# A change to a kernel

A Trainium2 kernel in raw Bass. Each change is traced through the code before it is run; then its result is given, and at the end why.

## The inputs

From the reference program:

~~~python
D_MODEL = 1024
BATCH = 1
SEQ = 512
DEPTH = 1
N_META = 16
BLOCK = 128
LEAD = BLOCK
FOX_HD = 64
FOX_HEADS = D_MODEL // FOX_HD
FOX_W = FOX_HEADS * FOX_HD
RET_HEADS = 4
RET_DK = D_MODEL // (2 * RET_HEADS)
RET_DV = 2 * RET_DK
RET_QK = RET_HEADS * RET_DK
RET_V = RET_HEADS * RET_DV
D_FF = ((8 * D_MODEL // 3 + 127) // 128) * 128
IN_SIZES = (FOX_W, FOX_W, FOX_W, FOX_HEADS, RET_QK, RET_QK, RET_V, RET_V, D_MODEL, D_MODEL)
N_IN = sum(IN_SIZES)
IN_SPLITS = [int(s) for s in np.cumsum(IN_SIZES)[:-1]]
EPS = 1e-6
GN_EPS = 1e-5
ROPE_BASE = 10000.0
FORGET_BIAS_INIT = 3.0
NEG = -1e30
_first_inputs = first_inputs
_narrow_inputs = first_inputs
CHUNK = 64
EPS_2 = 1e-5
N_BRANCH = 2
GMLP_BLOCK = 128
GMLP_WIDTH = 1024
GMLP_GROUPS = 8
GMLP_GDIM = GMLP_WIDTH // GMLP_GROUPS
SSM_INNER = 2 * D_MODEL
SSM_HEAD_DIM = 64
SSM_HEADS = SSM_INNER // SSM_HEAD_DIM
SSM_GROUPS = 4
SSM_HPG = SSM_HEADS // SSM_GROUPS
SSM_STATE = 128
SSM_CONV = 4
SSM_CHUNK = CHUNK
def setup_inputs(seed=0):
    out = dict(first_inputs(seed))
    for name, value in second_inputs(seed + 1).items():
        if name != "x":
            out[name + "_2"] = value
    for name, value in third_inputs(seed + 2).items():
        if name != "x":
            out[name + "_3"] = value
    return out
def setup_inputs(seed=0):
    import zlib
    import numpy as np
    out = dict(_drawn_inputs(seed))
    spreads = {}
    factors = {}
    for name, (base, spread) in spreads.items():
        noise = np.random.default_rng([zlib.crc32(name.encode()), seed]).standard_normal(out[name].shape)
        drawn = base * np.exp(spread * noise) if base else spread * noise
        out[name] = jnp.asarray(drawn.astype(out[name].dtype))
    for name, factor in factors.items():
        out[name] = (out[name] * factor).astype(out[name].dtype)
    return out
~~~

## The kernel

This version passes the check below. Parts that the changes do not touch are left out, as marked.

~~~python
from contextlib import ExitStack
import numpy as np
import concourse.bass as bass
from concourse import mybir
F32 = mybir.dt.float32
ALU = mybir.AluOpType
ACT = mybir.ActivationFunctionType
AX = mybir.AxisListType
P = 128
T = 512
META = 16
TM = T + META
HALF = TM // 2
NT = T // P
D = 1024
KD = D // P
# ... lines 17 to 29 left out
def cols(buf, start, width, rows=P, row0=0):
# ... lines 31 to 55 left out
    def wait(self, n=None):
        self.eng.wait_ge(*self.sem(self.n if n is None else n))
class Product:
    def __init__(self, stream, weights, kt, slots, columns, width, ksplit=1, depth=None):
        self.stream, self.kt, self.slots, self.columns, self.width, self.ksplit = stream, kt, slots, columns, width, ksplit
# ... lines 61 to 73 left out
    def slot(self, u):
        s = self.slot_of(u)
        return self.stream.ring[:, s * SLOT:s * SLOT + self.kt * self.width].rearrange("p (k n) -> p k n", n=self.width)
# ... lines 77 to 81 left out
        kt = min(self.kt, self.depth - k0)
        for c0, width, column in self.columns(k // self.ksplit):
# ... lines 84 to 93 left out
    def wait_full(self, pe, k):
        s = self.slot_of(k % WEIGHT_SLOTS)
        pe.wait_ge(self.stream.full[s], self.loads[s] + (k // WEIGHT_SLOTS + 1) * 16 * self.parts)
    def done(self, group):
        return self.stream.used, self.first + (group + 1) * self.ksplit
# ... lines 99 to 111 left out
        self.plans = []
        self.at = 0
    def run(self, eng, plan, ahead=True):
# ... lines 115 to 122 left out
class Kernel:
    def __init__(self, nc, ctx):
        self.nc, self.ctx = nc, ctx
        self.sems = Semaphores(nc, ctx, 146)
        self.own_act, self.own_dve, self.own_pool = (Own(ctx.enter_context(nc.semaphore(f"own_{name}"))) for name in ("act", "dve", "pool"))
        self.stream = WeightStream(nc, ctx)
        self.ps = ctx.enter_context(nc.psum_tensor("psum", [P, 8 * T], F32))
        self.ident, self.ones, self.head_ones, self.causal = (self.sb(ctx, name, P) for name in ("identity", "ones", "head_ones", "causal_mask"))
# ... lines 131 to 137 left out
    def bank(self, b, width=T, rows=P, at=0):
        return self.ps[0:rows, b * T + at:b * T + at + width]
    def wide(self, b, width, rows=P):
        return self.bank(b, rows=rows) if width == T else self.ps[0:rows, b * T:(b + 2) * T].rearrange("p (h n) -> p h n", n=T)[:, :, 0:HALF]
    def sb(self, ctx, name, width, rows=P):
        return ctx.enter_context(self.nc.sbuf_tensor(name, [rows, width], F32))
# ... lines 144 to 146 left out
    def __init__(self, K, X, U, gain, eps, made, width=T, bank=6):
        self.K, self.X, self.U, self.gain, self.eps, self.made, self.width, self.first_bank = K, X, U, gain, eps, made, width, bank
# ... lines 149 to 174 left out
        act.activation(self.u(c), self.x(c), ACT.Copy, scale=self.gain(c)).then_inc(self.unscaled.h, 1)
# ... lines 176 to 195 left out
        K, own = self.K, self.K.own_act.of(act)
        r = self.r() if self.width == T else split(self.r())
        act.wait_ge(*self.summed(1))
        own(act.activation(r, K.wide(self.first_bank, self.width), ACT.Ln, scale=1.0 / D, bias=K.eps[self.eps][:, :]))
# ... lines 200 to 214 left out
        act.activation(self.u(c), self.x(c), ACT.Copy, scale=self.gain(c)).then_inc(self.unscaled.h, 1)
# ... lines 216 to 235 left out
class DoubleNorm(ScaledNorm):
# ... lines 237 to 251 left out
        K = self.K
# ... lines 253 to 262 left out
        act.activation(self.u(c), self.x(c), ACT.Copy, scale=self.K.gains[:, c:c + 1]).then_inc(self.unscaled.h, 1)
# ... lines 264 to 275 left out
    def late_sum_pe(self, pe):
        for c in (KD - 2, KD - 1):
            pe.wait_ge(*self.squared(c + 1))
            first = self.sum_of(pe, 6, self.square(c), start=False, stop=c == KD - 1)
            second = self.sum_of(pe, 7, self.second_square(c), start=False, stop=c == KD - 1)
        first.then_inc(self.summed.h, 1)
        second.then_inc(self.summed.h, 1)
    def root_act(self, act):
        K, own, r, second = self.K, self.K.own_act.of(act), self.first_r, self.second_r
        act.wait_ge(*self.summed(1))
        own(act.activation(r, K.bank(6), ACT.Ln, scale=1.0 / D, bias=K.eps[self.eps][:, :]))
        own.wait()
        act.activation(second, r, ACT.Exp, scale=-1.0).then_inc(self.rooted.h, 1)
# ... lines 289 to 291 left out
        own(act.activation(second, second, ACT.Ln, scale=1.0 / D, bias=K.eps[self.second_eps][:, :]))
        own.wait()
        act.activation(second, second, ACT.Exp, scale=-0.5).then_inc(self.rooted.h, 1)
    def scale_dve(self, dve, done):
        K, own, first, second = self.K, self.K.own_dve.of(dve), self.first_r, self.second_r
# ... lines 297 to 306 left out
class FeedForward:
    BANK = {1: 6, 2: 0, 6: 1, 3: 2, 4: 3, 5: 4, 7: 5}
    UP_ORDER, DOWN_ORDER = (1, 2, 3, 6, 5, 7, 4), (1, 2, 6, 5, 7, 3, 4)
    def __init__(self, K, X, U, up, down, norm, width=T, conv=None, out=None):
        self.K, self.X, self.U, self.up, self.down, self.norm, self.width, self.conv, self.out = K, X, U, up, down, norm, width, conv, out
# ... lines 312 to 316 left out
        self.one, self.three, self.five, self.copied = (take(self.jobs) for _ in range(4))
# ... lines 318 to 324 left out
    def work(self, at, width=None):
        return self.K.work[:, at:at + (self.H if width is None else width)]
    def hidden(self, a, part=None):
        at = a * self.width
# ... lines 329 to 340 left out
        at = self.BANK[m] * T
# ... lines 342 to 348 left out
        K = self.K
# ... lines 350 to 366 left out
        K, own = self.K, self.K.own_pool.of(pool)
        n, pairs = self.weights_of(plan, k)
        at = plan.slot_of(k) * SLOT
# ... lines 370 to 406 left out
        K, norm, up = self.K, self.norm, self.up
# ... lines 408 to 425 left out
        K, up = self.K, plan is self.up
# ... lines 427 to 456 left out
        elif m in (2, 6):
            pe.wait_ge(*self.read_three(j))
        elif m in (5, 7):
# ... lines 460 to 467 left out
        kt, part = {1: (0, 0), 2: (1, 0), 3: (1, 1), 7: (0, 1)}[m]
# ... lines 469 to 480 left out
        kt, half = {1: (0, 0), 2: (1, 0), 3: (1, 1), 7: (0, 1)}[m]
# ... lines 482 to 515 left out
    def silu_act(self, act, g):
        gate = self.acc(0) if self.conv else self.work(self.c_at(g), self.width)
# ... lines 518 to 546 left out
        K, norm = self.K, self.norm
# ... lines 548 to 591 left out
        K, own = self.K, self.K.own_dve.of(dve)
# ... lines 593 to 600 left out
        before = [own(dve.tensor_scalar(acc[ct], raw[ct], weight[ct][0], vector(K, name_b)(channel[ct]), ALU.mult, ALU.add))
                  for ct in range(2)]
# ... lines 603 to 617 left out
        own, at, up = self.K.own_dve.of(dve), 2 * c * TM, self.up.groups
# ... lines 619 to 635 left out
        self.buf, self.width, self.top = buf, width, 0
    def put(self, width):
        at = self.top
        self.top += width
        assert self.top <= self.width, (self.top, self.width)
        return at
    def __call__(self, at, width, rows=slice(0, P)):
        return self.buf[rows, at:at + width]
    def blocks(self, at, count, stride, width, rows=slice(0, P)):
# ... lines 645 to 648 left out
    def two(self, first, second, count, stride, width, rows=slice(0, P)):
        return self.strided(first, (stride, count), (second - first, 2), (1, width), rows=rows)
def by(ap, n):
    return ap.rearrange("p (x n) -> p x n", n=n)
# ... lines 653 to 661 left out
        self.buf, self.pitch, self.start, self.stride, self.work, self.sums = buf, pitch, start, stride, work, sums
    def tile(self, c, part):
        at = self.start + c * self.stride + part * self.H
# ... lines 665 to 668 left out
        at = self.sums(i, p)
# ... lines 670 to 673 left out
        kt, part = {1: (0, 0), 2: (1, 0), 3: (1, 1), 7: (0, 1)}[m]
# ... lines 675 to 692 left out
class Sevens:
# ... lines 694 to 696 left out
    def __init__(self, K, plans, banks, sums_at, parts_at, made=None, after=None, by_token=()):
        self.K, self.banks, self.sums_at, self.parts_at, self.made = K, banks, sums_at, parts_at, made
        self.after, self.by_token = after, by_token
# ... lines 700 to 703 left out
        self.one, self.copied, self.three, self.read_three, self.five, self.read_five = (take(n) for _ in range(6))
# ... lines 705 to 707 left out
    def job(self, plan, c=0):
        return self.jobs.index((plan, c))
    def slot(self, plan, k):
        return self.slots.index((plan, k))
# ... lines 712 to 717 left out
    def bank(self, x):
        return by(self.K.bank(self.banks[x]), self.H)
# ... lines 720 to 725 left out
        plan, k = self.slots[n]
        return self.K.stream.used, plan.first + (2 * k + 2 if plan in self.by_token else k + 1)
    def sums_pool(self, pool, n, before_last=lambda: None):
        K, own = self.K, self.K.own_pool.of(pool)
        plan, k = self.slots[n]
        if plan in self.by_token:
            self.token_sums_pool(pool, n)
            return self.last_token_sums_pool(pool, n)
        at, pairs = plan.slot_of(k) * SLOT, plan.kt // 2
# ... lines 735 to 748 left out
        plan, k = self.slots[n]
# ... lines 750 to 756 left out
        plan, k = self.slots[n]
# ... lines 758 to 770 left out
        return sum(plan in self.by_token for plan, _ in self.slots[:n])
# ... lines 772 to 776 left out
        i, kt = {1: (0, 0), 2: (0, 1), 4: (1, 1), 7: (1, 0)}[m]
        return plan.slot((2 * k + i) % WEIGHT_SLOTS)[:, 2 * p + kt, 0:256]
    def token_job_pe(self, pe, j, source, ready):
        plan, c = self.jobs[j]
# ... lines 781 to 803 left out
        i, kt = {1: (0, 0), 2: (0, 1), 4: (1, 1), 7: (1, 0)}[m]
        return plan.slot(k % WEIGHT_SLOTS)[:, 2 * p + kt, i * P:(i + 1) * P]
    def job_pe(self, pe, j, source, ready, by_pair=False):
        K = self.K
        plan, c = self.jobs[j]
        if plan in self.by_token:
# ... lines 810 to 840 left out
    def done(self, j):
        plan, c = self.jobs[j]
        if plan in self.by_token:
            return plan.done(c) if c % 2 else self.halfway(c // 2 + 1)
        return plan.done(c)
# ... lines 846 to 919 left out
HALF_BANK = 256
# ... lines 921 to 926 left out
class FirstMixer:
    def __init__(self, K, d, tables, X, U, plans, scratch, norm):
        self.K, self.d, self.tables, self.X, self.U, self.plans, self.scratch, self.norm = K, d, tables, X, U, plans, scratch, norm
        self.V = lambda name: vector(K, name)
# ... lines 931 to 936 left out
        work, at = K.work, lambda start: lambda i, p: start + i * 2 * T + p * HALF_BANK
# ... lines 938 to 945 left out
        A = self.A = Arena(self.K.work, WORK)
# ... lines 947 to 954 left out
        self.km, self.sums, self.cm = A.put(FOX_PAIRS * 2 * META), A.put(TM), A.put(FOX_HEADS * META)
# ... lines 956 to 963 left out
        self.fz, self.fm, self.fa, self.one, self.cmask = (self.rv + i * TM for i in range(5))
# ... lines 965 to 976 left out
    def take_signals(self):
        K = self.K
        self.s = {name: K.sems.take(n) for name, n in dict(
# ... lines 980 to 982 left out
            k_done=4, squared=12, summed=12, rooted=12, tile_read=12, km_ready=16, u_ready=1, vm_made=2, vm_read=2,
# ... lines 984 to 987 left out
            k_turned=4, k_scaled=4, ret_scored=4, decayed=4, qx_ready=4, states=4, stated=4, ret_out=4, deviated=4, rooted_ret=4,
# ... lines 989 to 1029 left out
    def weights(self, sp, name):
        self.K.stream.run(sp, self.plans[name])
# ... lines 1032 to 1278 left out
    def weigh_heads_pe(self, pe, first):
# ... lines 1280 to 1284 left out
        for u in (first, first + 2):
            i = self.units()[u][2]
            for t in range(i + 1):
                for h in range(2):
                    last = pe.matmul(self.pair_bank(pair)[half(h), i * P:(i + 1) * P], A(self.v + t * D + (2 * pair + h) * 64, 64),
                                     A(self.pts[(u + h) % 4] + t * P, P), start=u % PAIR_UNITS == 0 and t == 0, stop=False,
                                     skip_group_check=True)
# ... lines 1292 to 1517 left out
    def scalar(self, act):
        K, A, S, V = self.K, self.A, self.s, self.V
# ... lines 1520 to 1643 left out
    def retention_act(self, act):
        K, A, S, V = self.K, self.A, self.s, self.V
# ... lines 1646 to 1661 left out
    def late_side_act(self, act, ends, slot):
        A, S, V, D = self.A, self.s, self.V, self.side
# ... lines 1664 to 1683 left out
    def vector(self, dve):
        K, A, S, V = self.K, self.A, self.s, self.V
# ... lines 1686 to 1854 left out
    def retention_dve(self, dve, own):
        K, A, S, V = self.K, self.A, self.s, self.V
# ... lines 1857 to 1860 left out
        for h in range(RET_HEADS):
# ... lines 1862 to 1868 left out
            for c in range(1, NT):
                own.wait()
                step = dve.scalar_tensor_tensor(out=R[c], in0=R[c - 1], scalar=A(self.zeta + RET_HEADS + h, 1),
# ... lines 1872 to 1905 left out
    def late_side_dve(self, dve, own, ends, slot):
        S, D = self.s, self.side
# ... lines 1908 to 1927 left out
    def outputs_dve(self, dve, own):
        A, S, D = self.A, self.s, self.outs
        dve.wait_ge(*S["ret_out"](RET_HEADS))
        dve.wait_ge(*S["gb_open"](8))
        D = self.side
# ... lines 1933 to 1959 left out
class SecondMixer:
# ... lines 1961 to 2052 left out
    def weights(self, sp, name):
        self.K.stream.run(sp, self.plans[name])
# ... lines 2055 to 2065 left out
    def done(self, place):
        name, c, plan = self.channel(place)
        return plan.done(c // 2) if c % 2 else self.s["first"](place // 2 + 1)
# ... lines 2069 to 2348 left out
    def scalar(self, act):
        K, A, S, V = self.K, self.A, self.s, self.V
# ... lines 2351 to 2387 left out
        D = self.dense
# ... lines 2389 to 2421 left out
    def gate_act(self, act, j, at, bias, name):
        plan, c = self.dense.jobs[j]
        act.wait_ge(*self.dense.read_all(j + 1))
        for t in (2 * c, 2 * c + 1):
            gate = self.A(at + t * T, T)
# ... lines 2427 to 2437 left out
    def begin_act(self, act, j):
        S = self.s
        act.wait_ge(*self.side.read_all(j + 1))
        for i in range(2):
            t = 2 * j + i
            act.activation(self.A(self.xs + t * T, T), self.raw(i), ACT.Identity, scale=self.V("ssm_conv_w_2")(3 * 24 + t),
                           bias=self.V("ssm_conv_b_2")(t)).then_inc(S["begun"].h, 1)
# ... lines 2445 to 2455 left out
    def gelu_act(self, act, j):
# ... lines 2457 to 2459 left out
        gate = A(at, 2 * T) if j < 4 else A.strided(at, (2 * D, 2), (1, T))
# ... lines 2461 to 2519 left out
    def vector(self, dve):
        K, A, S, V = self.K, self.A, self.s, self.V
# ... lines 2522 to 2646 left out
    def taps_dve(self, dve, own, j):
        for i in range(2):
# ... lines 2649 to 2651 left out
            for n in range(1, 4):
                step = dve.scalar_tensor_tensor(out=x[:, n:T], in0=raw[:, 0:T - n], scalar=self.V("ssm_conv_w_2")((3 - n) * 24 + t), in1=x[:, n:T],
# ... lines 2654 to 2659 left out
    def times_dve(self, dve, own):
# ... lines 2661 to 2664 left out
        dve.wait_ge(*self.plans["dt"].done(0))
# ... lines 2666 to 2692 left out
    def convolve_dve(self, dve, own, place):
# ... lines 2694 to 2696 left out
        dve.wait_ge(*self.done(place))
        own(dve.tensor_scalar(acc, bank, tap[0], self.V("ssm_conv_b_2")(t), ALU.mult, ALU.add))
        for n in range(1, 4):
            own.wait()
            step = dve.scalar_tensor_tensor(out=acc[:, n:T], in0=bank[:, 0:T - n], scalar=tap[n], in1=acc[:, n:T], op0=ALU.mult, op1=ALU.add)
# ... lines 2702 to 2760 left out
    def normalize_dve(self, dve, own, g):
# ... lines 2762 to 2769 left out
        dve.tensor_tensor(vn, vn, self.every_block(self.bias, g), ALU.add).then_inc(S["normed"].h, 1)
# ... lines 2771 to 2790 left out
NSA_HEADS = 8
NSA_GROUPS = 2
CMP_BLOCK = 32
CMP_STRIDE = 16
CMP = (T - CMP_BLOCK) // CMP_STRIDE + 1
CW = 32
BUCKETS = 32
BIAS_W = T
# ... lines 2799 to 2801 left out
KK = CMP_BLOCK // 2
GATE_W = 3 * NSA_HEADS
# ... lines 2804 to 2811 left out
class ThirdMixer:
    def __init__(self, K, d, tables, X, U, plans, scratch, norm):
# ... lines 2814 to 2818 left out
        norm.first_r = self.A(self.tmp, T)
    def places(self):
# ... lines 2821 to 2826 left out
        self.bias = A.put(7 * 2 * T)
        self.w1, self.kv2, self.win = self.bias, self.bias + 4096, self.bias + 5120
        self.ks = self.bias + NSA_HEADS * BIAS_W
        self.q = A.put(4 * T)
        self.vv = A.put(2 * T + HEAD)
        self.L, self.pt = A.put(3 * T), A.put(2 * T)
        self.lc, self.ptc = A.put(8 * CW), A.put(2 * P)
        self.kc, self.vbd = A.put(2 * CW), A.put(8 * HEAD)
# ... lines 2835 to 2841 stand in the diff
        self.tmp = A.put(T)
        self.q_raw, self.k_raw, self.kv_raw = self.mixed, self.mixed + 4 * T, self.r
        self.sq_q, self.sq_k = self.L, self.mixed + 6 * T
# ... lines 2845 to 2847 left out
        self.lcs = (self.lc, rest + 3 * T, rest + 3 * T + 8 * CW, self.tmp)
        self.f = [self.mixed + i * T for i in range(4)] + [self.L + i * T for i in range(5)] + [rest + i * T for i in range(4)]
        nsa_top = A.top
        A.top = self.bias + (-self.bias) % P
# ... lines 2852 to 2855 left out
        self.masks = self.tmp
# ... lines 2857 to 2859 left out
        self.be, self.ce = (self.low, self.lora), (self.starts, self.hid_k)
        self.g2 = self.k
        self.bn, self.cn = 0, 4 * T
    def take_signals(self):
        K = self.K
        self.s = {name: K.sems.take(n) for name, n in dict(
# ... lines 2866 to 2873 stand in the diff
            scored=64, scaled=64, probs=64, weighted=64, turned=64, copied=64, weighed=16, y_copied=4,
            c_scored=4, c_biased=4, c_probs=4, c_weighted=4, c_turned=4, c_copied=4, c_weighed=4, c_cleared=1).items()}
    def take_scan_signals(self):
        K = self.K
        self.z = {name: K.sems.take(n) for name, n in dict(
# ... lines 2879 to 2882 left out
            mean=4, squared=4, var=4, inverse=4, lifted=4, logged=2, gate=4, gate_copied=4,
            scaled=4, shifted=4, out=4, out_even=4).items()}
        self.made = K.sems.take(KD)
# ... lines 2886 to 2893 stand in the diff
        sp.dma_start(A(self.seen, 1), tb["cmp_seen"]).then_inc(S["const_a"].h, 16)
        for at, src in ((self.w2, d["cmp_w2_3"][0][0]), (self.w2 + HEAD, d["cmp_w2_3"][0][1])):
# ... lines 2896 to 2900 left out
        sp.dma_start(A(self.lora, T, half(0)), d["w2_3"][0]).then_inc(S["lora_landed"].h, 16)
        sp.dma_start(A(self.lora, T, half(1)), d["a2_3"][0]).then_inc(S["lora_landed"].h, 16)
# ... lines 2903 to 2909 stand in the diff
        self.weights(sp, "rwkv_in")
        sp.wait_ge(*S["y_copied"](4))
# ... lines 2912 to 2915 left out
        self.weights(sp, "w_out3")
    def weights(self, sp, name):
        self.K.stream.run(sp, self.plans[name])
    def gpsimd(self, pool):
# ... lines 2920 to 2922 left out
        pool.memset(A(self.lc, 8 * CW), 0.0)
        pool.memset(A(self.kc, 2 * CW), 0.0)
# ... lines 2925 to 2931 stand in the diff
            pool.wait_ge(*S["summed_w"](t + 1))
            pool.tensor_tensor(f["sg"], f["cl"], f["sg"], ALU.subtract).then_inc(S["ex_ready"].h, 1)
            pool.wait_ge(*S["kk_ready"](t + 1))
            pool.tensor_tensor(f["ma"], f["a"], f["kk"], ALU.mult).then_inc(S["ma_ready"].h, 1)
# ... lines 2936 to 2948 left out
    def feature_buffers(self, t):
        at = [self.A(x, T) for x in self.f]
        odd = t % 2
        return dict(sg=at[9 if odd else 0], a=at[10 if odd else 1], sq=at[11 if odd else 2], cl=at[12 if odd else 3],
                    kk=at[4], ma=at[5], k2=at[6], t1=at[7], e_pos=at[8])
    def chunks_of(self, t, which):
        return by(self.A(self.ar + which * 4 * T + t * T, T), CHUNK)
    def tensor(self, pe):
        S = self.s
        self.norm.early_sum_pe(pe)
        self.nsa_in_pe(pe)
# ... lines 2960 to 2969 stand in the diff
        self.rwkv_slot_pe(pe, 1)
        self.hidden_pe(pe)
        pe.wait_ge(*S["k_scaled"](1))
        for b in range(2):
            pe.wait_ge(*S["q_ready"](b + 1))
# ... lines 2975 to 2980 stand in the diff
        self.second_pe(pe)
        self.kk_sum_pe(pe, 0)
# ... lines 2983 to 2999 left out
    def nsa_in_pe(self, pe):
        K, A, S, U, plan = self.K, self.A, self.s, self.U, self.plans["nsa_in"]
# ... lines 3002 to 3024 left out
        for t in range(NT):
            for kt in range(KD):
                last = pe.matmul(K.bank(6 + t // 2, 256, P, (t % 2) * 256), U[:, kt * TM + t * P:kt * TM + (t + 1) * P],
                                 plan.slot(3)[:, kt, 0:256], start=kt == 0, stop=kt == KD - 1)
# ... lines 3029 to 3049 stand in the diff
    def rwkv_tile_pe(self, pe, n):
        K, S, plan = self.K, self.s, self.plans["rwkv_in"]
# ... lines 3052 to 3054 left out
        if n < 3:
            pe.wait_ge(*(S["q_squared"](4) if n < 2 else S["kv_copied"](2)))
# ... lines 3057 to 3061 left out
        last.then_inc(*((K.stream.used, 1) if ct else (S["rw_done"].h, 1)))
    def rwkv_done(self, n):
# ... lines 3064 to 3077 stand in the diff
        pe.wait_ge(*S["const_b"](16 * 6))
        pe.matmul(K.bank(2, HEAD, 2 * CMP), A(self.hid_k, 2 * CMP), A(self.w2, HEAD), start=True, stop=True)
        for g in range(NSA_GROUPS):
            last = pe.matmul(K.bank(2, HEAD, P, (1 + g) * HEAD), A(self.hid_v + g * P, P), A(self.w2 + HEAD, HEAD), start=True, stop=True)
        last.then_inc(S["second"].h, 1)
    def turn_kc_pe(self, pe):
        K, A, S = self.K, self.A, self.s
        pe.wait_ge(*S["kc_scaled"](1))
        pe.transpose(K.bank(2, 2 * CMP, P, 256), A(self.kx + HEAD, 2 * HEAD, slice(0, 2 * CMP)), K.ident[0:2 * CMP, 0:2 * CMP])\
            .then_inc(S["kc_turned"].h, 1)
    def lora_pe(self, pe, t):
        K, A, S = self.K, self.A, self.s
        f = self.lora + t * P
        if t == 0:
            pe.wait_ge(*S["low_ready"](1))
            pe.wait_ge(*S["lora_landed"](16 * 2))
            pe.wait_ge(*S["k_ready"](2))
# ... lines 3095 to 3098 left out
    def kk_sum_pe(self, pe, t):
        K, S = self.K, self.s
        pe.wait_ge(*S["kk_squared"](t + 1))
        if t == 0:
            pe.wait_ge(*S["kv_copied"](2))
# ... lines 3104 to 3106 left out
    def bonus_pe(self, pe, t):
        K, S = self.K, self.s
        pe.wait_ge(*S["t1_ready"](t + 1))
        if t == 0:
            pe.wait_ge(*S["activated"](2))
        elif t == 1:
            pe.wait_ge(*S["kc_ready"](2))
            pe.wait_ge(*S["vbd_ready"](8))
# ... lines 3115 to 3119 left out
    TILES = (3, 0, 2, 1)
# ... lines 3121 to 3128 left out
    def attention_pe(self, pe):
# ... lines 3130 to 3132 left out
        pe.wait_ge(*S["k_ready"](2))
        pe.wait_ge(*S["cleared"](1))
        pe.wait_ge(*S["kc_ready"](2))
        pe.wait_ge(*S["bonus_copied"](4))
        for s in range(n + 5):
            if s < n:
                i, _, j, g, br = units[s]
# ... lines 3140 to 3156 left out
    def weigh_four_pe(self, pe, units, four):
# ... lines 3158 to 3164 left out
        for tile in range(2):
            i, _, _, g, br = units[4 * four + tile]
            for t in range(i + 1):
                for u in (4 * four + tile, 4 * four + 2 + tile):
                    last = pe.matmul(self.y_half(i, g, units[u][2]), A(self.vv + t * 2 * P + br * P + g * HEAD, HEAD),
                                     A(self.pts[u % 5] + t * P, P), start=four % 8 == 0 and t == 0, stop=br == 1 and t == i,
                                     skip_group_check=True)
        last.then_inc(S["weighed"].h, 1)
    def compressed_pe(self, pe, x, part):
# ... lines 3174 to 3185 left out
        else:
            pe.wait_ge(*S["c_copied"](x + 1))
            for g in range(NSA_GROUPS):
                for j in range(4):
                    last = pe.matmul(self.y_half(i, g, j), A(self.vbd + g * 256 + j * HEAD, HEAD), A(self.ptc + g * P, P),
                                     start=False, stop=True, skip_group_check=True)
            last.then_inc(S["c_weighed"].h, 1)
    def scalar(self, act):
        K, A, S, V = self.K, self.A, self.s, self.V
        plan = self.plans["nsa_in"]
        self.norm.root_act(act)
        for i in range(2):
            act.wait_ge(*S["kv_scaled"](i + 1))
            for par in range(2):
                for g in range(NSA_GROUPS):
                    last = act.activation(A(self.kv2 + i * T + g * 256, 256, half(par)),
                                          A(self.kv_raw + i * T, T, half(g))[:, par:T:2], ACT.Copy)
        last.then_inc(S["kv_laid"].h, 1)
        for t in range(NT):
            act.wait_ge(*(S["q_done"](t + 1) if t < NT - 1 else plan.done(2)))
            act.activation(A(self.q_raw + t * T, T), K.bank(2 + t), ACT.Copy)
# ... lines 3207 to 3214 stand in the diff
                act.activation(A.blocks(self.vv + at, 2, 2 * P, P), bank[:, :, P:2 * P], ACT.Copy).then_inc(S["kv_copied"].h, 1)
        act.wait_ge(*S["q_means"](1))
# ... lines 3217 to 3224 stand in the diff
            act.wait_ge(*S["q_turned"](j + 1))
            act.activation(A(self.q + j * T, T), K.bank(j), ACT.Copy, scale=V("q_norm_g_3")(0)).then_inc(S["q_ready"].h, 1)
        act.wait_ge(*S["rw_ready"](2))
# ... lines 3228 to 3233 stand in the diff
            for g in range(NSA_GROUPS):
                last = act.activation(A(self.ks + (2 * g + b) * T, T, half(g)), K.bank(b)[half(g)], ACT.Copy,
# ... lines 3236 to 3245 stand in the diff
        self.rwkv_stay_act(act, 2)
        self.root_kk_act(act, 0)
        self.exps_act(act, 0)
        act.wait_ge(*S["kc_means"](1))
        act.activation(A(self.kms, 1, slice(0, 2 * CMP)), A(self.kms, 1, slice(0, 2 * CMP)), ACT.Sqrt).then_inc(S["kc_rooted"].h, 1)
# ... lines 3251 to 3255 left out
        act.wait_ge(*S["kc_turned"](1))
        for g in range(NSA_GROUPS):
            act.activation(A(self.kc + g * CW, CMP, half(g)), K.ps[half(g), 2 * T + 256 + g * CMP:2 * T + 256 + (g + 1) * CMP], ACT.Copy,
                           scale=A(self.ngain, 1, half(g))).then_inc(S["kc_ready"].h, 1)
# ... lines 3260 to 3283 left out
    def lora_act(self, act, t):
# ... lines 3285 to 3288 left out
        elif t == 1:
            act.wait_ge(*S["k_turned"](2))
# ... lines 3291 to 3294 left out
        act.activation(f["a"], K.bank(1), ACT.Sigmoid, bias=V("a0_3")(t)).then_inc(S["lora_read"].h, 1)
# ... lines 3296 to 3315 left out
    def bonus_act(self, act, t):
        S = self.s
        act.wait_ge(*S["bonus_summed"](t + 1))
        act.activation(self.A(self.bonus + t * T, T), self.K.bank(3 - t % 2), ACT.Copy).then_inc(S["bonus_copied"].h, 1)
    def attention_act(self, act):
# ... lines 3321 to 3323 left out
        for s in range(n + 3):
            if s >= 3:
# ... lines 3326 to 3330 left out
                act.activation(A(self.pts[u % 5], (i + 1) * P), K.bank(2 + u % 2, (i + 1) * P), ACT.Copy).then_inc(S["copied"].h, 1)
# ... lines 3332 to 3338 left out
            if s < n and step == 5:
                act.wait_ge(*S["c_biased"](x + 1))
                seen = by(A(self.lcs[x], 8 * CW), CW)[:, :, 0:8 * self.TILES[x] + 7]
                act.activation(seen, seen, ACT.Exp, scale=-SCALE).then_inc(S["c_probs"].h, 1)
            if s < n and step == 10:
# ... lines 3344 to 3346 left out
                act.activation(A(self.ptc, 2 * P), K.bank(6, 2 * P, P, 2 * P), ACT.Copy).then_inc(S["c_copied"].h, 1)
# ... lines 3348 to 3352 left out
    def copy_y_act(self, act, x):
# ... lines 3354 to 3357 left out
        act.activation(A.blocks(self.mixed + i * P, NT, T, P), by(K.bank(self.y_bank_of(i)), P), ACT.Copy).then_inc(S["y_copied"].h, 1)
    def vector(self, dve):
        K, A, S, V = self.K, self.A, self.s, self.V
# ... lines 3361 to 3370 left out
        for i in range(2):
            by_stride = A(self.kv2 + i * T, T).rearrange("p (g c b) -> p b g c", g=NSA_GROUPS, b=8)
            for a in range(2):
                pos = cols(K.vectors, K.column["cmp_pos_3"] + i * KK + a * 8, 8)
                dve.tensor_tensor(A(self.win + (i * KK + a * 8) * 2 * CMP, 8 * 2 * CMP).rearrange("p (b g c) -> p b g c", b=8, g=NSA_GROUPS),
                                  by_stride[:, :, :, a:a + CMP], pos.unsqueeze(2).unsqueeze(3).to_broadcast([P, 8, NSA_GROUPS, CMP]),
                                  ALU.add).then_inc(S["windows"].h, 1)
        self.norm.settle_dve(dve)
        for t in range(NT):
            dve.wait_ge(*S["q_squared"](t + 1))
# ... lines 3381 to 3384 left out
        dve.wait_ge(*S["kv_copied"](4))
        own(dve.tensor_reduce(A(self.ms + 32, 16), by(A(self.sq_k, 2 * T), HEAD), AX.X, ALU.add))
        own.wait()
        dve.tensor_scalar(A(self.ms + 32, 16), A(self.ms + 32, 16), 1.0 / HEAD, 1e-6, ALU.mult, ALU.add).then_inc(S["k_means"].h, 1)
# ... lines 3389 to 3396 left out
        dve.wait_ge(*S["k_rooted"](1))
# ... lines 3398 to 3400 left out
        dve.tensor_tensor(k_heads, k_heads, spread(A(self.ms + 32, 16), HEAD), ALU.mult).then_inc(S["k_scaled"].h, 1)
        self.rwkv_shift_dve(dve, 0)
        dve.wait_ge(*S["gates_read"](1))
        gate = A(self.gates, GATE_W)[:, 0:GATE_W:3]
        dve.tensor_scalar(gate, gate, A(self.seen, 1), None, ALU.mult).then_inc(S["gates_read"].h, 1)
# ... lines 3406 to 3427 left out
    def compressed_keys_dve(self, dve, own):
# ... lines 3429 to 3431 left out
        dve.wait_ge(*S["second"](1))
        own(dve.tensor_tensor(x, K.bank(2, HEAD, 2 * CMP), A(self.b2k, HEAD, rows), ALU.add))
        for g in range(NSA_GROUPS):
            for rep in range(4):
                part = slice(32 * rep, 32 * rep + 32)
                dve.tensor_tensor(A(self.vbd + g * 256 + rep * HEAD, HEAD, part), K.ps[part, 2 * T + (1 + g) * HEAD:2 * T + (2 + g) * HEAD],
                                  A(self.b2v, HEAD, part), ALU.add).then_inc(S["vbd_ready"].h, 1)
# ... lines 3439 to 3442 left out
        dve.tensor_scalar(ms, ms, 1.0 / HEAD, 1e-6, ALU.mult, ALU.add).then_inc(S["kc_means"].h, 1)
    def scale_compressed_dve(self, dve, own):
# ... lines 3445 to 3447 left out
        dve.wait_ge(*S["kc_rooted"](1))
# ... lines 3449 to 3485 left out
    def attention_dve(self, dve, own):
# ... lines 3487 to 3493 left out
        for s in range(n + 1):
            if s < n:
                i, _, j, g, br = units[s]
# ... lines 3497 to 3503 left out
            if s:
                u = s - 1
                i, _, j, g, br = units[u]
# ... lines 3507 to 3517 left out
    def compressed_scores_dve(self, dve, own, x):
        K, A, S = self.K, self.A, self.s
        i, seen = self.TILES[x], 8 * self.TILES[x] + 7
# ... lines 3521 to 3523 left out
        bias = by(A(self.bias, NSA_HEADS * BIAS_W), BIAS_W)[:, :, first:first + CMP_STRIDE * (seen - 1) + 1:CMP_STRIDE]
# ... lines 3525 to 3534 left out
    def compressed_share_dve(self, dve, own, x):
        A, S = self.A, self.s
        i, seen = self.TILES[x], 8 * self.TILES[x] + 7
# ... lines 3538 to 3593 left out
    def scan_pe(self, pe):
# ... lines 3595 to 3727 left out
        for t in N:
# ... lines 3729 to 3732 left out
            for h, c, e in self.pairs():
                at = (b + 1 + h) * T + c * P
                right = A.strided(self.v + t * T + (h * NT + c) * CHUNK, (self.an - self.v, 2), (1, CHUNK), rows=half(e))
                last = pe.matmul(K.ps[half(e), at:at + P], at_inv(t)(h * NT + c, e), right, start=True, stop=True,
                                 skip_group_check=True)
# ... lines 3738 to 3883 left out
    def scan_act(self, act):
# ... lines 3885 to 3887 left out
        def copy(dst, src, name):
            act.activation(dst, src, ACT.Copy).then_inc(Z[name].h, 1)
# ... lines 3890 to 3938 left out
        for t in N:
            act.wait_ge(*Z["gate"](t + 1))
# ... lines 3941 to 3956 left out
    def scan_dve(self, dve):
        K, A, S, Z, V = self.K, self.A, self.s, self.z, self.V
# ... lines 3959 to 4040 left out
        for ct in range(KD):
# ... lines 4042 to 4044 left out
            dve.wait_ge(*(Z["out_even"](ct // 2 + 1) if ct % 2 == 0 else plan.done(ct // 2)))
# ... lines 4046 to 4054 left out
def block(start, step=256, width=256):
    return lambda k: [(0, width, k * step + start)]
def pair(second):
    return lambda k: [(0, P, k * P), (P, P, k * P + second)]
def plan_weights(K, d):
    S, plans = K.stream, {}
    def add(name, weights, kt, slots, columns, width=256, ksplit=1, depth=None):
        plans[name] = Product(S, weights, kt, slots, columns, width, ksplit, depth)
# ... lines 4063 to 4069 left out
    add("ret_q", w, KD, 2, block(3088))
    add("ret_k", w, KD, 2, block(3600))
    add("ret_v", w, KD, 4, block(4112))
    late = dict(ret_g=(w, 5136), gate_a1=(w, 6160), w_o_fox=(d["w_o_fox"][0], 0), gate_b1=(w, 6160 + D))
    plans["late"] = MixedProduct(S, [(late[name][0], late[name][1] + c * 256) for name, c in LATE], KD)
    add("w_o_ret", d["w_o_ret"][0], KD, 4, block(0))
    add("w_out1", d["w_out"][0], KD, 4, block(0))
    add("ffn2_up", d["w_ffn2_in"][0], KD, KF, pair(FF))
    add("ffn2_down", d["w_ffn2_out"][0], KD, 3 * KD // 2, block(0), 256, 3, KF)
    w = d["w_in_2"][0]
    add("dt", w, KD, 1, block(9216, 0, SSM_HEADS), SSM_HEADS)
    add("bc", w, KD, 4, block(6144 + 2 * D))
    add("xs", w, KD, 8, block(6144))
    add("gmlp_u", w, KD, 4, block(2048))
    add("gmlp_v", w, KD, 4, block(3072))
    add("ssm_z", w, KD, 8, block(4096))
    add("gate_a2", w, KD, 4, block(0))
    add("w_proj_a", d["w_proj_a_2"][0], KD, 4, block(0))
    add("gate_b2", w, KD, 4, block(1024))
    add("w_proj_b", d["w_proj_b_2"][0], KD, 8, block(0), 256, 2)
    add("w_out2", d["w_out_2"][0], KD, 4, block(0))
# ... lines 4091 to 4097 stand in the diff
    add("ffn_down3", d["ffn_down_3"][0], KD, 3 * KD // 2, block(0), 256, 3, KF)
    return plans
def start_gains(K):
    return slice(K.column["norm_ffn1"], K.column["norm_ffn1"] + KD)
# ... lines 4102 to 4107 left out
def start_sync(sp, K, d, tables, X, up):
# ... lines 4109 to 4114 left out
    rest = slice(gains.stop, VECTOR_ROWS)
    sp.dma_start(K.vectors[:, rest], d["vectors"][:, rest]).then_inc(K.tables_landed.h, 16)
    for dst, name in ((K.ident, "ident"), (K.head_ones, "head_ones"), (K.causal, "causal")):
        sp.dma_start(dst[:, :], tables[name]).then_inc(K.tables_landed.h, 16)
def three_blocks_kernel(nc, d, tables, columns, scratch, sums, out):
    with ExitStack() as ctx:
# ... lines 4121 to 4125 left out
        V = lambda name: vector(K, name)
# ... lines 4127 to 4272 left out
~~~

## The check

Each version is built for the chip and then run in the instruction-level simulator with its race detector on. The run must end, and the outputs must be finite and agree with the reference within bounds. A version can fail by a data race, a semaphore race, a deadlock, NaN or inf, wrong values, a read of memory that it has not written, or a refusal by the build. The simulator fills memory that was never written with NaN and refuses most reads of bytes that still belong to an earlier tile.

## Change 1, to the kernel above

~~~diff
--- before.py
+++ after.py
@@ -2835,7 +2835,7 @@
         self.hid_k, self.hid_v = A.put(2 * CMP), A.put(8 * CW)
         self.w2, self.b2k, self.b2v = A.put(2 * HEAD), A.put(HEAD), A.put(HEAD)
         self.kx = A.put(3 * HEAD)
-        self.gates, self.gw, self.seen = A.put(NT * GATE_W), A.put(KD * GATE_W), A.put(1)
+        self.gates, self.gw, self.seen = A.put(NT * GATE_W), A.put(HALF_BANK + GATE_W), A.put(1)
         self.ms, self.kms, self.ngain = A.put(48), A.put(1), A.put(3)
         self.stat_min, self.stat_sum = A.put(64), A.put(64)
         self.tail, self.cmp_stat = A.put(8), A.put(24)
@@ -2866,8 +2866,8 @@
             const_a=16 * 4, const_b=16 * 6, bias_landed=16 * P // LINES, lora_landed=16 * 2, scan_landed=16,
             cleared=1, k_cleared=1, mix_weights=1,
             kv_laid=1, kv_scaled=2, windows=4, q_done=3, q_squared=4, q_means=1, q_rooted=1, q_scaled=4, q_turned=4, q_ready=4,
-            k_done=2, kv_copied=4, k_means=1, k_rooted=1, k_scaled=1, k_turned=2, k_ready=2, gates_done=1, gates_read=2,
-            hidden=2, activated=2, second=1, kc_means=1, kc_rooted=1, kc_scaled=1, kc_turned=1, kc_ready=2, vbd_ready=8,
+            k_done=2, kv_copied=4, k_means=1, k_rooted=1, k_scaled=1, k_turned=2, k_ready=2, gates_read=2,
+            hidden=1, hidden_copied=1, hidden_turned=1, activated=2, second=1, kc_means=1, kc_rooted=1, kc_scaled=1, kc_turned=1, kc_ready=2, vbd_ready=8,
             rw_done=14, rw_stay=14, rw_ready=14,
             low_ready=2, lora_done=4, lora_read=4, kk_squared=4, kk_summed=4, kk_rooted=4, summed_w=4, ex_ready=4, exps=4,
             kk_ready=4, ma_ready=4, r_ready=4, features=4, t1_ready=4, bonus_summed=4, bonus_copied=4, bonus_ready=4,
@@ -2886,8 +2886,8 @@
     def early_sync(self, sp):
         A, S, d, tb = self.A, self.s, self.d, self.tables
         sp.wait_ge(*self.norm.made(KD))
-        sp.dma_start(by(A(self.gw, KD * GATE_W), GATE_W),
-                       d["w_in_3"][0].rearrange("(k p) n -> p k n", p=P)[:, :, 1280:1280 + GATE_W]).then_inc(S["const_a"].h, 16)
+        sp.dma_start(A(self.gw, HALF_BANK + GATE_W), d["w_in_3"][0][(KD - 1) * P:KD * P, 1024:1024 + HALF_BANK + GATE_W])\
+            .then_inc(S["const_a"].h, 16)
         for i in range(2):
             sp.dma_start(by(A(self.w1 + i * KK * P, KK * P), P), d["cmp_w1_3"][0][i].rearrange("(k p) m -> p k m", p=P))\
                 .then_inc(S["const_a"].h, 16)
@@ -2903,7 +2903,8 @@
     def sync(self, sp):
         A, S, Z, d, tb = self.A, self.s, self.z, self.d, self.tables
         self.weights(sp, "nsa_in")
-        sp.wait_ge(*S["hidden"](2))
+        self.weights(sp, "nsa_last")
+        sp.wait_ge(*S["hidden"](1))
         for p in range(0, P, LINES):
             shifted = bass.AP(self.scratch.tensor, P - 1 - p, [[2 * T - 1, LINES], [2 * T * LINES, NSA_HEADS], [1, BIAS_W]])
             sp.dma_start(by(A(self.bias, NSA_HEADS * BIAS_W, slice(p, p + LINES)), BIAS_W), shifted).then_inc(S["bias_landed"].h, 16)
@@ -2925,7 +2926,7 @@
         pool.memset(A(self.hid_v, 8 * CW), 0.0)
         pool.memset(A(self.vv + 2 * T, HEAD), 0.0)
         pool.memset(A(self.vbd, 8 * HEAD), 0.0).then_inc(S["cleared"].h, 1)
-        pool.wait_ge(*S["hidden"](2))
+        pool.wait_ge(*S["hidden"](1))
         pool.memset(A(self.ks, 4 * T), 0.0).then_inc(S["k_cleared"].h, 1)
         for t in range(RWKV_TILES):
             f = self.feature_buffers(t)
@@ -2960,10 +2961,8 @@
         self.rwkv_slot_pe(pe, 0)
         for j in range(4):
             pe.wait_ge(*S["q_scaled"](4))
-            if j < 2:
-                pe.wait_ge(*S["kv_copied"](4))
-            elif j == 2:
-                pe.wait_ge(*S["gates_read"](1))
+            pe.wait_ge(*S["kv_copied"](4))
+            pe.wait_ge(*S["gates_read"](1))
             for t in range(NT):
                 last = pe.transpose(self.K.bank(j, P, P, t * P), self.A(self.sq_q + t * T + j * P, P), self.K.ident[:, :])
             last.then_inc(S["q_turned"].h, 1)
@@ -2975,6 +2974,7 @@
             for t in range(NT):
                 last = pe.transpose(self.K.bank(b, P, P, t * P), self.A(self.k_raw + t * 2 * P + b * P, P), self.K.ident[:, :])
             last.then_inc(S["k_turned"].h, 1)
+        self.turn_hidden_pe(pe)
         self.rwkv_tile_pe(pe, 4)
         self.lora_pe(pe, 0)
         self.rwkv_tile_pe(pe, 5)
@@ -3029,21 +3029,20 @@
             if t == 1:
                 last.then_inc(S["k_done"].h, 1)
         last.then_inc(K.stream.used, 1)
-        plan.wait_full(pe, 4)
+        plan, width = self.plans["nsa_last"], HALF_BANK + GATE_W
+        plan.wait_full(pe, 0)
         pe.wait_ge(*S["kv_laid"](1))
-        pe.wait_ge(*S["q_squared"](1))
         pe.wait_ge(*S["const_a"](16 * 4))
         for t in range(NT):
+            if t > 1:
+                pe.wait_ge(*S["q_squared"](t - 1))
             for kt in range(KD):
-                token_tile = U[:, kt * TM + t * P:kt * TM + (t + 1) * P]
-                last = pe.matmul(K.bank(t // 2, 256, P, (t % 2) * 256), token_tile, plan.slot(4)[:, kt, 0:256],
-                                 start=kt == 0, stop=kt == KD - 1)
-                gate = pe.matmul(K.bank(2, GATE_W, P, t * GATE_W), token_tile, A(self.gw + kt * GATE_W, GATE_W),
+                weights = plan.slot(0)[:, kt, 0:width] if kt < KD - 1 else A(self.gw, width)
+                last = pe.matmul(K.bank(t, width), U[:, kt * TM + t * P:kt * TM + (t + 1) * P], weights,
                                  start=kt == 0, stop=kt == KD - 1)
             if t == 1:
                 last.then_inc(S["k_done"].h, 1)
         last.then_inc(K.stream.used, 1)
-        gate.then_inc(S["gates_done"].h, 1)
     def rwkv_slot_pe(self, pe, k):
         for n in (2 * k, 2 * k + 1):
             self.rwkv_tile_pe(pe, n)
@@ -3064,14 +3063,22 @@
         return self.plans["rwkv_in"].done(n // 2) if n % 2 else self.s["rw_done"](n // 2 + 1)
     def hidden_pe(self, pe):
         K, A, S = self.K, self.A, self.s
+        pe.wait_ge(*S["windows"](4))
+        pe.wait_ge(*S["q_ready"](4))
+        for kk in range(KK):
+            for i in range(2):
+                last = pe.matmul(K.bank(3, P)[self.by_window(i)], A(self.win + (i * KK + kk) * 2 * CMP, 2 * CMP),
+                                 A(self.w1 + (i * KK + kk) * P, P), start=kk == 0, stop=kk == KK - 1, skip_group_check=True)
+        last.then_inc(S["hidden"].h, 1)
+    def by_window(self, i):
+        return slice(64 * i, 64 * i + 2 * CMP)
+    def turn_hidden_pe(self, pe):
+        K, A, S = self.K, self.A, self.s
+        pe.wait_ge(*S["hidden_copied"](1))
         for i in range(2):
-            pe.wait_ge(*S["windows"](2 * i + 2))
-            if i == 0:
-                pe.wait_ge(*S["q_ready"](4))
-            for kk in range(KK):
-                last = pe.matmul(K.bank(3, 2 * CMP, P, i * 2 * CMP), A(self.w1 + (i * KK + kk) * P, P),
-                                 A(self.win + (i * KK + kk) * 2 * CMP, 2 * CMP), start=kk == 0, stop=kk == KK - 1)
-            last.then_inc(S["hidden"].h, 1)
+            rows = self.by_window(i)
+            last = pe.transpose(K.bank(3 - i, 2 * CMP, P, 2 * P), A(self.tmp, P, rows), K.ident[rows, rows])
+        last.then_inc(S["hidden_turned"].h, 1)
     def second_pe(self, pe):
         K, A, S = self.K, self.A, self.s
         pe.wait_ge(*S["activated"](2))
@@ -3207,8 +3214,8 @@
             act.activation(A(self.sq_q + t * T, T), K.bank(2 + t), ACT.Square).then_inc(S["q_squared"].h, 1)
         for br in range(2):
             for b in range(2):
-                bank = by(K.bank((6 if br == 0 else 0) + b), 256)
-                act.wait_ge(*(S["k_done"](br + 1) if b == 0 else plan.done(3 + br)))
+                bank = by(K.ps[:, 2 * b * T:(2 * b + 2) * T], T) if br else by(K.bank(6 + b), 256)
+                act.wait_ge(*(S["k_done"](br + 1) if b == 0 else self.plans["nsa_last"].done(0) if br else plan.done(3)))
                 at = b * 4 * P + br * P
                 act.activation(A.blocks(self.k_raw + at, 2, 2 * P, P), bank[:, :, 0:P], ACT.Copy)
                 act.activation(A.blocks(self.sq_k + at, 2, 2 * P, P), bank[:, :, 0:P], ACT.Square)
@@ -3217,8 +3224,8 @@
         act.activation(A(self.ms, 32), A(self.ms, 32), ACT.Sqrt).then_inc(S["q_rooted"].h, 1)
         act.wait_ge(*S["k_means"](1))
         act.activation(A(self.ms + 32, 16), A(self.ms + 32, 16), ACT.Sqrt).then_inc(S["k_rooted"].h, 1)
-        act.wait_ge(*S["gates_done"](1))
-        act.activation(A(self.gates, NT * GATE_W), K.bank(2, NT * GATE_W), ACT.Sigmoid).then_inc(S["gates_read"].h, 1)
+        act.activation(by(A(self.gates, NT * GATE_W), GATE_W), by(K.ps[:, 0:NT * T], T)[:, :, HALF_BANK:HALF_BANK + GATE_W],
+                       ACT.Sigmoid).then_inc(S["gates_read"].h, 1)
         act.wait_ge(*S["mix_weights"](1))
         self.rwkv_stay_act(act, 0)
         for j in range(4):
@@ -3228,6 +3235,11 @@
         act.activation(A(self.low, T, half(0)), A(self.low, T, half(0)), ACT.Tanh).then_inc(S["low_ready"].h, 1)
         act.activation(A(self.glow, T), A(self.glow, T), ACT.Sigmoid).then_inc(S["low_ready"].h, 1)
         self.rwkv_stay_act(act, 1)
+        act.wait_ge(*S["hidden"](1))
+        for i in range(2):
+            rows = self.by_window(i)
+            last = act.activation(A(self.tmp, P, rows), K.bank(3, P)[rows], ACT.Copy)
+        last.then_inc(S["hidden_copied"].h, 1)
         for b in range(2):
             act.wait_ge(*S["k_cleared"](1))
             act.wait_ge(*S["k_turned"](b + 1))
@@ -3236,10 +3248,10 @@
                                       scale=A(self.ngain + 1 + b, 1, half(g)))
             last.then_inc(S["k_ready"].h, 1)
         act.wait_ge(*S["cleared"](1))
-        act.wait_ge(*S["hidden"](2))
-        act.activation(A(self.hid_k, 2 * CMP), K.bank(3, 2 * CMP), ACT.Gelu_apprx_tanh, bias=V("cmp_b1_3")(0)).then_inc(S["activated"].h, 1)
+        act.wait_ge(*S["hidden_turned"](1))
+        act.activation(A(self.hid_k, 2 * CMP), K.bank(3, 2 * CMP, P, 2 * P), ACT.Gelu_apprx_tanh, bias=V("cmp_b1_3")(0)).then_inc(S["activated"].h, 1)
         act.activation(by(A(self.hid_v, 8 * CW), CW)[:, :, 0:CMP].rearrange("p (g x) n -> p g x n", g=NSA_GROUPS),
-                       by(K.bank(3, 2 * CMP, P, 2 * CMP), CMP).unsqueeze(2).to_broadcast([P, NSA_GROUPS, 4, CMP]),
+                       by(K.bank(2, 2 * CMP, P, 2 * P), CMP).unsqueeze(2).to_broadcast([P, NSA_GROUPS, 4, CMP]),
                        ACT.Gelu_apprx_tanh, bias=V("cmp_b1_3")(1)).then_inc(S["activated"].h, 1)
         self.square_kk_act(act, 0)
         self.lora_act(act, 0)
@@ -4091,7 +4103,8 @@
     add("ffn_up2", d["ffn_w_up_2"][0], KD, KF, pair(FF))
     add("ffn_down2", d["ffn_w_down_2"][0], KD, 3 * KD // 2, block(0), 256, 3, KF)
     w = d["w_in_3"][0]
-    add("nsa_in", w, KD, 5, lambda k: [(0, 256, (512, 0, 256, 768, 1024)[k])])
+    add("nsa_in", w, KD, 4, lambda k: [(0, 256, (512, 0, 256, 768)[k])])
+    add("nsa_last", w, KD - 1, 1, block(1024, 0, HALF_BANK + GATE_W), HALF_BANK + GATE_W)
     add("rwkv_in", w, KD, RWKV_IN // 2, lambda k: [(P * i, P, 1304 + P * RWKV_ORDER[2 * k + i]) for i in range(2)])
     add("w_out3", d["w_out_3"][0], KD, 4, block(0))
     add("ffn_up3", d["ffn_up_3"][0], KD, KF, lambda k: [(0, P, k * P + FF), (P, P, k * P)])
~~~

### Trace

1. Hunks in order.
- `places`: `gw` goes from `KD*GATE_W` = 192 to 256+24 = 280 columns.
- Signals: `gates_done` is removed, `hidden` goes 2→1, `hidden_copied` and `hidden_turned` are new.
- `early_sync`: `gw` loads rows 896..1023, columns 1024..1303 of `w_in_3`; still one `const_a` increment of 16.
- `sync`: runs the new plan `nsa_last`; bias DMAs wait `hidden(1)`.
- `gpsimd`: the `ks` memset waits `hidden(1)`.
- `tensor`: every q transpose waits `kv_copied(4)` and `gates_read(1)`; `turn_hidden_pe` follows the k transposes.
- `nsa_in_pe`: one 280-wide group per tile t in bank t, with `q_squared(t-1)` waits.
- `hidden_pe`: operands swapped; output is bank 3, columns 0..127, rows 0..61 and 64..125. `turn_hidden_pe` transposes `tmp` into banks 3 and 2, columns 256..317.
- `scalar`: k/v are read from banks 0..3; the sigmoid reads columns 256..279 of banks 0..3; a new copy goes from bank 3 to `tmp`; the gelus read banks 3 and 2 at column 256.
- Plans: `nsa_in` 5→4 slots; `nsa_last` has kt 7, width 280.

2. Weights. The slot needs 7·280 = 1960 columns; the passing plans hold 8·256 = 2048, so it fits. kt 0..6 come from the slot, kt 7 from `gw`, whose rows `(KD-1)*P:KD*P` match. Columns 1024..1279 are the old slot 4 and 1280..1303 the old gates. `depth` for kt = 7 is set in omitted lines. The total slot count stays 5, so ring positions of later plans are unchanged. `K.stream.used` increments once, and `nsa_last.done(0)` is `first + 1`, the same number as the old `plan.done(4)`. Arena growth is 88 columns; the total cannot be formed.

3. Banks in `nsa_in_pe`. ACT reads raw q from `K.bank(2 + t)` and raises `q_squared`. For t = 2, bank 2 waits `q_squared(1)`; for t = 3, bank 3 waits `q_squared(2)`. Each increment sits on the last ACT read of that bank. Banks 0 and 1 were written at the same point before, then behind `q_squared(1)`, which is now absent for t = 0, 1. ACT reaches `kv_laid` after `kv_scaled(2)`, which follows the reads of the raw kv; `pe.wait_ge(kv_laid(1))` remains. The earlier users of banks 0 and 1 are in omitted lines. 280 fp32 fit one 512-column bank.

4. ACT k/v copies, br = 1. b = 0 reads banks 0 and 1 after `k_done(2)`, raised on t = 1, while PE writes banks 2 and 3: different banks. b = 1 reads banks 2 and 3 after `nsa_last.done(0)`. The view is [P, 2, 512], with k at 0:128 and v at 128:256, as before. The sigmoid lost its wait on `gates_done`, but it comes after the `nsa_last.done(0)` wait in ACT's stream, so all four groups are complete. Shapes are [P, 4, 24] on both sides.

5. q transposes overwrite banks 0..3 and now all wait `gates_read(1)`. Cycle? The sigmoid follows `q_means` and `k_means`, from DVE, which needs `kv_copied(4)`. None depends on `q_turned`. `rwkv_slot_pe(0)` before it waits `q_squared(4)`; tile n = 2 waits `kv_copied(2)`, so these tiles use banks 4, 5, 6, outside 0..3. DVE's increment of `gates_read` follows its own wait for 1, so value 1 is ACT's. No cycle forms.

6. `hidden_pe` accumulation. CMP = 31, so M = 62. Group 0 covers quadrants 0–1, group 1 quadrants 2–3, both start at kk = 0. The Trainium skill (PSUM — Partial Sum Buffer) states that a first matmul clears bits only on the quadrants it writes and that groups in different quadrants of one bank are independent. Output starts at 0 and 64 are legal column positions. Bank 3's prior reader is ACT's q copy, covered by `q_ready(4)`. `hidden(1)` is on the last matmul, which completes last. `w1` and `win` alias `bias` and `ks`, whose writers wait `hidden(1)`, now after all 32 matmuls.

7. Deadlock around `hidden_copied`. PE order: slot 1, `hidden_pe`, k transposes, `turn_hidden_pe`. ACT: `rw_ready(2)`, `rwkv_stay_act(1)`, wait `hidden(1)`, copy, then `k_turned`. `rwkv_stay_act(1)` depends on slot 1, earlier on PE. ACT's copy needs nothing after `hidden_pe`. PE's k transposes use banks 0 and 1 while ACT reads bank 3. The waits resolve.

8. `tmp`: who else holds it? `norm.first_r = self.A(self.tmp, T)`, `lcs[3] = self.tmp`, `masks = self.tmp`. `first_r` is written by `root_act` on ACT at the start, behind `own.wait()`, and read by DVE in `scale_dve`/`settle_dve`. `settle_dve` precedes DVE's `q_means`, `k_means` and `q_scaled` increments, and ACT waits `q_means(1)` before the new copy. Whether the last read of `first_r` itself is fenced depends on omitted lines; DVE's queue is FIFO, and `own.wait()` calls stand between. Later use as `lcs[3]` comes in attention, after `kc_ready(2)`, downstream of the transposes. A pool memset of `lcs` regions is printed only for `lc`; lines 2920–2922 and 2845–2847 are omitted. The Exp reads `seen` = 8·TILES[x]+7 columns: x = 0, 1, 2, 3 give 31, 7, 23, 15.

9. Does `lcs[3]` need zeros? The signal `c_cleared=1` and the `lc` memset show that unseen columns of the compressed probabilities are expected zero. For x = 3 the buffer is `tmp`, which held `first_r` (finite, non-zero), so a clear must already exist after the norm. If it lies later than `turn_hidden_pe`, nothing changes; if it lies earlier, the new copy leaves values in columns 0..127 of rows 0..61 and 64..125, in unseen columns 15..31 of heads 0..3. `c_cleared` is listed among the attention-phase signals, and `rest`-based buffers are feature buffers of the same middle phase. The place of the clear is not printed.

10. `turn_hidden_pe`, PSUM. i = 0: `tmp` rows 0..61, identity rows 0..61, into bank 3; i = 1: rows 64..125, identity `[64:126, 64:126]`, into bank 2. These are two row tiles; the Trainium skill (PSUM — Partial Sum Buffer) forbids different row tiles on one bank at once, and `3 - i` separates them. Bank 3's reader is fenced by `hidden_copied(1)`. Bank 2's last reader is the q copy j = 2, fenced by `q_ready(4)`. Only written rows of `tmp` are read. Output is [128, 62], hidden on partitions, as the gelu bias expects.

11. Gelus. The first reads bank 3 at 256..317, the second bank 2 at 256..317, after `hidden_turned(1)`. The next PE write to bank 2 is `second_pe`, behind `activated(2)`; `turn_kc_pe` overwrites 256..317 later, behind `kc_scaled`. `bonus_pe` t = 0 in bank 3 waits `activated(2)`. Between the turn and `second_pe` stand rwkv tiles 4, 5 and `lora_pe(0)`, which uses banks 0 and 1 (`lora_act` reads bank 1). Banks of tiles 4 and 5 are not printed; by step 5's pattern they cycle over 4..6.

12. Weighing. No printed line gives a certain fault. The riskiest new access is ACT's write into `tmp`; its read by PE is closed by `pe.wait_ge(*S["hidden_copied"](1))`, and its earlier DVE readers by the `q_means` chain. The open points, the clear of `lcs[3]` and the dropped `q_squared(1)` for banks 0 and 1, rest on omitted lines. The forecast is a pass.

Verdict before the run: it passes the check (chance of passing: 66 in 100).

### Result

The version passed the check. It also gave the right result on a Trainium2 chip.

## Why change 1 passed

A near version failed with a data race:

~~~text
PsumBankConflict: PSUM bank conflict (core 0): PE WRITE(psum) and the earlier PE WRITE(psum) both use PSUM bank 3, partitions 0-31, and nothing orders them: the earlier instruction is PE instruction #6931 and engine PE is only synchronized with PE instructions through #6922. PSUM collision: two Tensor Engine matmuls from different row tiles (stationary operands at SBUF partitions 0 and 64, tiling mode 64x128) write the same PSUM bank quadrant (partitions 0-127 and 0-127) without ordering. The PE array runs different row tiles of one tiling mode concurrently; on trn2 this is NRT error 1004 (PSUM_COLLISION) at 4 or more fp32 columns per matmul and silently wrong sums at 1-2 columns.
[cut]
~~~

From that version to this one:

~~~diff
--- before.py
+++ after.py
@@ -3078,5 +3078,5 @@
         for i in range(2):
             rows = self.by_window(i)
-            last = pe.transpose(K.bank(3, 2 * CMP, P, (2 + i) * P), A(self.tmp, P, rows), K.ident[rows, rows])
+            last = pe.transpose(K.bank(3 - i, 2 * CMP, P, 2 * P), A(self.tmp, P, rows), K.ident[rows, rows])
         last.then_inc(S["hidden_turned"].h, 1)
     def second_pe(self, pe):
@@ -3252,5 +3252,5 @@
         act.activation(A(self.hid_k, 2 * CMP), K.bank(3, 2 * CMP, P, 2 * P), ACT.Gelu_apprx_tanh, bias=V("cmp_b1_3")(0)).then_inc(S["activated"].h, 1)
         act.activation(by(A(self.hid_v, 8 * CW), CW)[:, :, 0:CMP].rearrange("p (g x) n -> p g x n", g=NSA_GROUPS),
-                       by(K.bank(3, 2 * CMP, P, 3 * P), CMP).unsqueeze(2).to_broadcast([P, NSA_GROUPS, 4, CMP]),
+                       by(K.bank(2, 2 * CMP, P, 2 * P), CMP).unsqueeze(2).to_broadcast([P, NSA_GROUPS, 4, CMP]),
                        ACT.Gelu_apprx_tanh, bias=V("cmp_b1_3")(1)).then_inc(S["activated"].h, 1)
         self.square_kk_act(act, 0)
~~~

The riskiest place is `turn_hidden_pe`. Its two transposes run back to back on PE with no wait between them. One reads `tmp` and `K.ident` at partitions 0..61, the other at 64..125 (`slice(64 * i, 64 * i + 2 * CMP)`, CMP = 31), so they are different row tiles, and both write all 128 PSUM partitions. The deciding rule is in the Trainium skill (PSUM — Partial Sum Buffer): different row tiles may not write one bank at the same time, and software must keep them apart. Disjoint columns do not help.

The near version wrote `K.bank(3, 2 * CMP, P, (2 + i) * P)`: bank 3, columns 256..317 and 384..445. Its message reports two PE writes to bank 3 from partitions 0 and 64, unordered. It names no source line, but the pair is these two transposes: their bank, start partitions and output partitions match the message, they are the only PE writes in that diff, and moving one of them to bank 2 removed the fault. Message and skill page agree.

`K.bank(3 - i, 2 * CMP, P, 2 * P)` sends the second transpose to bank 2, and the second gelu now reads bank 2 at columns 256..317. Bank 2 is free after `q_ready(4)`, and `second_pe` rewrites it only behind `activated(2)`. The matmuls of `hidden_pe` share bank 3 safely because they are column tiles, on quadrants 0–1 and 2–3.

The trace in hindsight. Step 10 decided it: "`3 - i` separates them" is the line the near version lacked. Step 12 placed the greatest risk at ACT's write into `tmp`, while the near version failed at the transposes of step 10.

Step 5 inferred "banks 4, 5, 6" for the rwkv tiles from waits alone, and step 11 reused that guess; the bank line is left out. Steps 2, 3, 8 and 9 rested on left-out lines.

The pass, with the right result on the chip for these inputs, answers the open doubts for this run: `depth` for `nsa_last`, banks 0 and 1 without `q_squared(1)`, the last read of `first_r`, and leftovers in `lcs[3]` gave no race and no wrong value.

To carry over. When a change adds back-to-back matmuls or transposes of one tiling mode whose SBUF operands start at different partitions (0 and 64 here) and whose outputs share a partition quadrant, check that their outputs go to different PSUM banks or are ordered by a wait or an explicit drain; different columns of one bank are not enough. After moving an output to another bank, check that bank's last reader, its next writer and the read that follows the move.
